# A change to a kernel

A Trainium2 kernel in Tile. Each change is traced through the code before it is run; then its result is given, and at the end why.

## The inputs

From the reference program:

~~~python
D_MODEL = 1024
BATCH = 1
SEQ = 128
DEPTH = 2
DEC_BATCH = 1
DEC_SEQ = 256
PAST_LEN = 128
GRID_W = 64
HEAD_DIM = 64
HY_CH = 256
NA_HEADS = 6
GQA_Q_HEADS = 6
GQA_KV_HEADS = 2
MIX_WIDTH = HY_CH + NA_HEADS * HEAD_DIM + GQA_Q_HEADS * HEAD_DIM
IN_WIDTH = 3 * HY_CH + 3 * NA_HEADS * HEAD_DIM + (GQA_Q_HEADS + 2 * GQA_KV_HEADS) * HEAD_DIM
D_FF = 2816
N_ADA = 9
SHORT_CONV = 3
HY_BANDS = 16
HY_EMB = 1 + 2 * HY_BANDS
HY_FILT_W = 64
HY_DECAY_TARGET = 1e-2
HY_FAST_PCT = 0.3
HY_SLOW_PCT = 1.5
NA_ROWS = 8
NA_COLS = 16
NA_QCOLS = 16
NA_KCOLS = 32
GQA_WINDOW = 128
BLK = 128
ROPE_BASE = 10000.0
EPS = 1e-6
NEG_INF = -1e30
kernel_name = "hymba_style_hyena_natten_swa_diffusion_step"
~~~

The reference program's inputs, by name, type and shape:

~~~text
x_prompt: float32 [1, 128, 1024]
x_sample: float32 [1, 256, 1024]
cache_na_k: float32 [1, 2, 128, 6, 64]
cache_na_v: float32 [1, 2, 128, 6, 64]
cache_gqa_k: float32 [1, 2, 128, 2, 64]
cache_gqa_v: float32 [1, 2, 128, 2, 64]
c: float32 [1, 1024]
c_ctx: float32 [1024]
ada_w: float32 [2, 1024, 9216]
ada_b: float32 [2, 9216]
norm_g: float32 [2, 3, 1024]
ffn_w1: float32 [2, 2, 1024, 2816]
ffn_w3: float32 [2, 2, 1024, 2816]
ffn_w2: float32 [2, 2, 2816, 1024]
w_in: float32 [2, 1024, 2560]
w_out: float32 [2, 1024, 1024]
hy_conv_w: float32 [2, 3, 768]
hy_conv_b: float32 [2, 768]
hy_filt_w1: float32 [2, 33, 64]
hy_filt_b1: float32 [2, 64]
hy_filt_w2: float32 [2, 64, 64]
hy_filt_b2: float32 [2, 64]
hy_filt_w3: float32 [2, 64, 512]
hy_freq: float32 [2, 2, 64]
hy_skip: float32 [2, 256]
na_q_g: float32 [2, 64]
na_k_g: float32 [2, 64]
na_rpb: float32 [2, 6, 15, 31]
gqa_q_g: float32 [2, 64]
gqa_k_g: float32 [2, 64]
gqa_sink: float32 [2, 6]
~~~

## The kernel

This version passes the check below. Parts that the changes do not touch are left out, as marked.

~~~python
import math
import numpy as np
import concourse.bass as bass
from concourse import mybir
F32 = mybir.dt.float32
F32R = mybir.dt.float32r
I32 = mybir.dt.int32
BF16 = mybir.dt.bfloat16
AF = mybir.ActivationFunctionType
ALU = mybir.AluOpType
P = 128
D = 1024
KD = D // P
NCTX = 128
NLAT = 256
NT = NCTX + NLAT
DEPTH = 2
D_FF = 2816
# ... lines 19 to 38 stand in the diff
LATE0 = 1
PAIRD = True
LDEL = 2
HDVE = (1, 3, 5, 7)
NADA = 9
HD = 64
NH = 6
HY = 256
# ... lines 47 to 54 left out
for _name, _w in (
    ("ada_b", DEPTH * NADA * KD), ("norm_g", DEPTH * 3 * KD), ("conv_w", DEPTH * 3 * 6), ("conv_b", DEPTH * 6),
    ("skip", DEPTH * 2), ("naq", DEPTH), ("nak", DEPTH), ("fb", 2), ("freq", 2), ("fscale", 3), ("sel", 4),
# ... lines 58 to 68 left out
def _build(ctx, tc, nc, A):
    cst = ctx.enter_context(tc.tile_pool(name="cst", bufs=1))
    rawp = ctx.enter_context(tc.tile_pool(name="rawp", bufs=NRAW))
    hip = ctx.enter_context(tc.tile_pool(name="hip", bufs=NSPL))
    lop = ctx.enter_context(tc.tile_pool(name="lop", bufs=NSPL))
    adap = ctx.enter_context(tc.tile_pool(name="adap", bufs=NADAB))
    tp = ctx.enter_context(tc.tile_pool(name="tp", bufs=NTP))
    ptp = ctx.enter_context(tc.tile_pool(name="ptp", bufs=1))
    smp = ctx.enter_context(tc.tile_pool(name="smp", bufs=16))
    psp = ctx.enter_context(tc.tile_pool(name="psp", bufs=4, space=bass.MemoryType.PSUM))
    ctx.enter_context(tc.manual_schedule())
    V, S, T = nc.vector, nc.scalar, nc.tensor
    def tt(name, dt=F32, w=388):
        return tp.tile([P, w], dt, tag="t", name=name)
    def ps(name, tag="b"):
        return psp.tile([P, 512], F32, tag=tag, name=name)
    def sm(name, w=64, dt=F32):
        t = smp.tile([P, 64], dt, tag="s", name=name)
        return t[:, :w]
    def load(src, dst):
        nc.sync.dma_start(out=dst, in_=src)
        return dst
    side = load
    def order2(nk, n, flip):
        if flip:
            return [(k, i) for i in range(n) for k in range(nk)]
        return [(k, i) for k in range(nk) for i in range(n)]
    xT = [cst.tile([P, NT], F32, name=f"xT{j}") for j in range(KD)]
    cb = cst.tile([P, 2, D], F32, name="cb")
# ... lines 98 to 104 stand in the diff
    mod = [cst.tile([P, NADA, KD, 2], F32, name=f"mod{l}") for l in range(DEPTH)]
    gsc = [cst.tile([P, 3, KD, 2], F32, name=f"gsc{l}") for l in range(DEPTH)]
    gb0 = cst.tile([P, KD], F32, name="gb0")
    junk = cst.tile([P, D], BF16, name="junk")
    mh = [cst.tile([P, 386], F32R, name=f"mh{k}") for k in range(KD)]
    ml = [cst.tile([P, 386], F32R, name=f"ml{k}") for k in range(KD)]
    accq = cst.tile([P, NT], F32, name="accq")
    ones = cst.tile([P, P], F32, name="ones")
    V.memset(ones, 1.0)
    def split(src, hi, lo):
        S.activation(hi, src, AF.Copy)
        V.tensor_tensor(lo, src, hi.bitcast(F32), op=ALU.subtract)
    jobs = []
    for l in range(DEPTH):
        for f in range(2):
            jobs += [(A["w13a"][l, f, k], 2 * MG * P) for k in range(KD)]
            jobs += [(A["w13"][l, f, m, q], KD * P) for m in range(MF - MG) for q in range(2)]
            for j in range(KD):
                jobs += [(A["w2"][l, f, j, :, a * P:b * P], (b - a) * P) for a, b in W2CUT]
            if f == 0:
                for g in (0, 1, 2, 3, 6, 5, 4):
                    if g == 6:
# ... lines 127 to 134 stand in the diff
    def issue(upto):
        while state["dma"] < min(upto, len(jobs)):
            src, n = jobs[state["dma"]]
            raw = rawp.tile([P, 1024], F32, tag="raw", name="raw")
            load(src, raw[:, :n])
            raws[state["dma"]] = raw
            state["dma"] += 1
    def ahead(upto=None):
        lim = state["cur"] + AHEAD if upto is None else upto
        while state["split"] < min(lim, len(jobs)):
            c = state["split"]
            issue(c + 1)
            raw, n = raws.pop(c), jobs[c][1]
            hi = hip.tile([P, 1024], F32R, tag="hi", name="whi")
            lo = lop.tile([P, 1024], F32R, tag="lo", name="wlo")
            split(raw[:, :n], hi[:, :n], lo[:, :n])
            splits[c] = hi, lo
            state["split"] += 1
            issue(c + NRAW)
    def get():
        b = state["cur"]
        ahead(b + 1)
        state["cur"] += 1
        return splits.pop(b)
    adaq = []
    def ada_load():
        if pend:
            u = pend.pop()
            w = adap.tile([P, D], F32, tag="ada", name="adaw")
            load(A["ada"][u], w)
            adaq.append((u, w))
    def ada_half(l, p, j, v, w):
        i, kind = divmod(p, 3)
        if kind == 1:
            dst, scale = gsc[l][:, i, j, v:v + 1], small("norm_g", (l * 3 + i) * KD + j)
        else:
            dst, scale = mod[l][:, p, j, v:v + 1], 0.5 if p in (2, 8) else 1.0
        V.tensor_tensor_reduce(
            out=junk, in0=w, in1=cb[:, v, :], scale=scale, scalar=small("ada_b", (l * NADA + p) * KD + j),
            op0=ALU.mult, op1=ALU.add, accum_out=dst,
        )
    def ada_tables(l):
        for p in (2, 8):
            t = small("ada_b", (l * NADA + p) * KD, KD)
# ... lines 179 to 188 left out
        V.tensor_tensor(t, t, g.to_broadcast([P, n, 2]), op=ALU.add)
# ... lines 190 to 208 left out
    def ada_tick(rate):
        credit[0] += 2 * rate
        while credit[0] >= 1.0:
            credit[0] -= 1.0
            ada_next()
    def need(l, p, j):
        while (l, p, j) not in done:
            ada_next()
    firsts = {}
    def chunk_load(c):
        a, b = CHUNK[c]
        n = (b - a) * P
        firsts[c] = [[tt("adw", w=NT) for _ in range(2)] for _ in range(KD)]
        for k in range(KD):
            for q in range(2):
                load(A["ada0"][q, k, :, a * P:b * P], firsts[c][k][q][:, :n])
    adm = {}
    def chunk_rows(c):
# ... lines 227 to 233 left out
        rows = tt("adr", w=NT)
        S.activation(rows[:, :n], pm[:, :n], AF.Copy)
        adm[c] = pm, rows
    def chunk_cols(c):
        a, b = CHUNK[c]
        n = b - a
        pm, rows = adm.pop(c)
# ... lines 241 to 250 left out
        done.update((0, p, j) for p in range(2) for j in range(a, b))
    def mm3(out, a, b, start, stop):
        (ah, al), (bh, bl) = a, b
        T.matmul(out, ah, bh, start=start, stop=False)
        T.matmul(out, ah, bl, start=False, stop=False)
        T.matmul(out, al, bh, start=False, stop=stop)
# ... lines 257 to 260 left out
        V.tensor_scalar(a, ss, inv, EPS, op0=ALU.mult, op1=ALU.add)
        V.tensor_scalar(r.bitcast(I32), a.bitcast(I32), 1, None, op0=ALU.logical_shift_right)
        G.tensor_scalar(r.bitcast(I32), r.bitcast(I32), -1.0, float(0x5F3759DF), op0=ALU.mult, op1=ALU.add)
        for _ in range(3):
# ... lines 265 to 269 left out
    def square_chunk(j):
        acc = accq
        sq = acc if j == 0 else tt("sq", w=NT)
        S.activation(sq, xT[j], AF.Square)
        if j:
            V.tensor_tensor(acc, acc, sq, op=ALU.add)
# ... lines 276 to 292 left out
    def stats2(r, dg=None):
        dg = spread_r(r) if dg is None else dg
        pr = ps("pr")
        T.matmul(pr[:, :NT], ones, dg, start=True, stop=True)
        R = tt("R", w=NT)
# ... lines 298 to 305 left out
    def explicit(l, i, R, ks):
        hs = [tt("h", w=NT) for _ in ks]
# ... lines 308 to 320 left out
    def update(l, p, j, py):
        need(l, p, j)
        for v, a, b in SEG:
            V.scalar_tensor_tensor(
                xT[j][:, a:b], py[:, a:b], mod[l][:, p, j, v:v + 1], xT[j][:, a:b], op0=ALU.mult, op1=ALU.add
            )
    def ffn(l, f, first, after):
# ... lines 328 to 337 left out
        PP = [ps(f"up{n}", "ab"[n % 2]) for n in range(2 * MG)]
        hk = []
        for k in range(KD):
            if first and k:
                first(k)
            hi, lo = get()
# ... lines 344 to 357 left out
            elif k == STAT[f][1]:
                R = stats2(rs)
# ... lines 360 to 387 left out
        for m in range(MG, MF):
            PQ = [ps(f"up{q}", "ab"[q]) for q in range(2)]
# ... lines 390 to 392 left out
            if m == MG:
                W = [get(), get()]
                for k in range(KD):
# ... lines 396 to 398 left out
                    if not first and 8 + k in HPLAN[f]:
                        hk += explicit(l, i, R, HPLAN[f][8 + k])
                    if PAIRD and k == LATE0:
                        late(0, PP[0], PP[1])
                ahead()
                if PAIRD or first:
                    late(m, *PQ)
                    continue
            else:
                for q in range(2):
                    W = get()
                    for k in range(KD):
                        up(q, W, k)
                    ahead()
                    if q == 0:
                        ada_tick(rate[0])
            t1 = tt("t1", w=NT)
            S.activation(t1, PQ[0][:, :NT], AF.Silu)
            V.tensor_tensor(t1, PQ[1][:, :NT], t1, op=ALU.mult)
            finish(m, t1)
            if m > MG:
                ada_tick(rate[0])
# ... lines 421 to 424 left out
        for j in range(KD):
            py = ps("dn", "a")
            for a, b in W2CUT:
                hi, lo = get()
                for k in range(a, b):
                    s = slice((k - a) * P, (k - a + 1) * P)
                    mm3(py[:, :NT], (hi[:, s], lo[:, s]), G[k], k == 0, k == MF - 1)
                if b < MF or j < DLATE:
                    ahead()
                    if b < MF and j < KD - 1:
                        ada_tick(rate[1])
            update(l, 2 if f == 0 else 8, j, py)
            after(j)
# ... lines 438 to 446 stand in the diff
        V.tensor_scalar(kq, arg, 1.0 / (2.0 * math.pi), MAGIC, op0=ALU.mult, op1=ALU.add)
        V.tensor_scalar(kq, kq, MAGIC, None, op0=ALU.subtract)
        c1 = 6.28125
        c2 = float(np.float32(0.0019350051879882812))
        c3 = 2.0 * math.pi - c1 - c2
# ... lines 452 to 458 stand in the diff
            self.feats = load(A["feats"], tt("feats", w=NT)[:33])
            load(A["sml"], sml)
            self.fw2 = load(A["fw2"], tt("fw2", w=HD))
        def load_b(self):
            self.w3 = [load(A["fw3"][:, i * HY:(i + 1) * HY], tt("w3", w=HY)) for i in range(2)]
        def load_c(self):
# ... lines 465 to 494 stand in the diff
            pt = [ps("taps") for _ in range(DEPTH)]
            rows = [slice(l * HD, (l + 1) * HD) for l in range(DEPTH)]
            c = slice(t * P, (t + 1) * P)
            for i in range(2):
                for l in range(DEPTH):
# ... lines 500 to 547 stand in the diff
        def work(budget):
            for g in list(bg):
                if budget <= 0:
                    return
                try:
                    budget -= next(g)
                except StopIteration:
                    bg.remove(g)
        def drain(g):
            while g in bg:
                try:
                    next(g)
                except StopIteration:
                    bg.remove(g)
        X = {}
        def loads():
            X["dft"] = dft = [tt(f"dft{i}", w=384 if i == 0 else HY) for i in range(7)]
            side(A["dft0"], dft[0])
            for i in range(6):
                side(A["dft1"][:, i], dft[1 + i])
        def loads2():
            X["nakg"] = side(A["rows"][l, :, 518:], tt("nakg", w=NT))
# ... lines 570 to 574 left out
        def loads3():
            X["gqg0"] = side(A["rows"][l, :, :384], tt("gqg0", w=NT))
            X["gqg1"] = side(A["rows"][l, :, 384:518], tt("gqg1", w=P + 6))
# ... lines 578 to 583 left out
        nq8 = sm("nq8", 1)
        V.tensor_scalar(nq8, small("naq", l), 0.125, None, op0=ALU.mult)
        uc, tm = {}, {}
        def conv(n):
# ... lines 588 to 590 left out
            for v, a, e in SEG:
                S.activation(
# ... lines 593 to 595 left out
            w3 = [small("conv_w", (l * 3 + q) * 6 + n) for q in range(3)]
            V.tensor_scalar(o[:, 1:386], up[:, 0:385], w3[0], small("conv_b", l * 6 + n), op0=ALU.mult, op1=ALU.add)
            for q in (1, 2):
                V.scalar_tensor_tensor(o[:, 1:386], up[:, q:q + 385], w3[q], o[:, 1:386], op0=ALU.mult, op1=ALU.add)
# ... lines 600 to 602 left out
        for grp in range(2):
            for i in range(3):
                pu[grp * 3 + i] = ps(f"hy{i}", "ab"[grp])
            for kb in range(4):
                hi, lo = get()
                for kk, i in order2(2, 3, kb == 3):
                    k = kb * 2 + kk
                    s = slice(kk * 384 + i * P, kk * 384 + (i + 1) * P)
                    mm3(pu[grp * 3 + i][:, :386], (hi[:, s], lo[:, s]), (mh[k], ml[k]), k == 0, k == KD - 1)
                ahead()
                if (grp, kb) == (0, HYS[0]):
                    rs = stats1()
                if (grp, kb) == (0, 3):
                    dg = spread_r(rs)
                ada_tick(MIXRATE[l][grp])
                if (grp, kb) == (1, HYS[1]):
                    R = stats2(rs, dg)
                if grp == 1 and kb > HYS[1]:
                    n = KD // (3 - HYS[1]) if HYS[1] != 0 else 3
                    c = kb - HYS[1] - 1
                    hn = explicit(l, 1, R, range(n * c, min(n * c + n, KD)))
                    settle(hk)
                    hk = hn
                    tm[c] = deferred(pu[c], R, "hyt")
        Y = [[None, None] for _ in range(KD)]
        def emit_y(t, src):
            Y[t] = [tt(f"yh{t}", F32R, NT), tt(f"yl{t}", F32R, NT)]
            split(src, *Y[t])
        def conv_bg():
            settle(hk)
            yield 1.0
            for n in [n for n in range(6) if n not in tm]:
                tm[n] = deferred(pu[n], R, "hyt")
                yield 0.55
            for n in range(6):
                conv(n)
                yield 1.2
# ... lines 640 to 665 stand in the diff
            nh = n // HD
            ss = sm("ss", 3 * nh)
            for t in range(3):
                q2 = tt("q2", w=NT)
                S.activation(q2[:, :n], pts[t][:, lo:lo + n], AF.Square)
                V.tensor_reduce(
                    ss[:, t * nh:(t + 1) * nh], heads(q2[:, :n]), axis=mybir.AxisListType.X, op=ALU.add
                )
            return rsqrt(ss, 3 * nh, 1.0 / HD)
        def scaled(dst, src, r, t, n):
            nh = n // HD
            V.tensor_tensor(
                heads(dst), heads(src),
                r[:, t * nh:(t + 1) * nh].rearrange("p (h o) -> p h o", o=1).to_broadcast([P, nh, HD]), op=ALU.mult,
            )
        def turn(srcs, i, name):
            pt = ps(name)
            for t in range(3):
                T.transpose(pt[:, t * P:(t + 1) * P], srcs[t][:, i * P:(i + 1) * P], ident)
            return pt
        def na_post(pts, isk):
# ... lines 687 to 695 left out
            for i in range(3):
                pt = turn(pts, i, "qkt")
                if isk:
                    S.activation(X["kTN0"][:, i * P:(i + 1) * P], pt[:, :P], AF.Copy, scale=small("nak", l))
                    S.activation(X["kTN"][i][:, P:], pt[:, P:NT], AF.Copy, scale=small("nak", l))
                else:
                    S.activation(X["qTN"][i], pt[:, :NT], AF.Copy, scale=nq8)
            if isk:
                kg = tt("kg", w=NT)
# ... lines 705 to 711 stand in the diff
            K1, K2 = kft[l][:, 0:3], kft[l][:, 3:6]
# ... lines 713 to 719 stand in the diff
                S.activation(zT[t], pz[:, :HY], AF.Copy)
# ... lines 721 to 727 stand in the diff
                else:
                    f = slice((ft - 1) * P, ft * P)
                    for n, mat in enumerate((Cl, Sl)):
                        for t in range(2):
                            T.matmul(
                                pre[:, n * HY:(n + 1) * HY], mat[t][:, f], zT[1 + t], start=(t == 0), stop=(t == 1)
                            )
                zr, zi = pre[:, :HY], pre[:, HY:]
                a, b, c, d = tt("ya", w=HY), tt("yb", w=HY), tt("yc", w=HY), tt("yd", w=HY)
                V.tensor_tensor(a, zr, K1[:, ft], op=ALU.mult)
                V.tensor_tensor(b, zi, K2[:, ft], op=ALU.mult)
                V.tensor_tensor(c, zi, K1[:, ft], op=ALU.mult)
                V.tensor_tensor(d, zr, K2[:, ft], op=ALU.mult)
                if ft < 2:
                    V.tensor_tensor(c[0:1], zi[0:1], K2[0:1, ft], op=ALU.mult)
                    V.memset(b[0:1], 0.0)
                    V.memset(d[0:1], 0.0)
                V.tensor_tensor(a, a, b, op=ALU.add)
                V.tensor_tensor(c, c, d, op=ALU.subtract)
                Yf.append((a, c))
                yield 2.0
# ... lines 749 to 755 stand in the diff
                    T.matmul(pc[:, P:NT], Yf[1 + f][0][:, cs], Cl[f], start=(f == 0), stop=False)
                    T.matmul(pc[:, P:NT], Yf[1 + f][1][:, cs], SiL[f], start=False, stop=(f == 1))
                y = tt("yhy", w=NT)
                for v, a, b in SEG:
                    zz = slice(1 + v + a, 1 + v + b)
                    V.scalar_tensor_tensor(
                        y[:, a:b], z[c][:, zz], small("skip", l * 2 + c), pc[:, a:b], op0=ALU.mult, op1=ALU.add
                    )
# ... lines 764 to 771 stand in the diff
        def hyena():
            yield from conv_bg()
# ... lines 774 to 783 stand in the diff
            pass
        def unit(kind, i, qi):
            u = Unit()
            u.kind, u.i, u.qi, u.n = kind, i, qi, 2 - qi
            return u
        def un_bias(u):
# ... lines 790 to 792 left out
                u.mask = [X["gmask"][u.qi]] * 2
        def un_norm(u):
            nm, n = u.nm, u.n
            sums, rec = nm[:, 4:4 + 2 * n], nm[:, 12:12 + 2 * n]
            if u.kind == "G":
                V.tensor_tensor(sums, sums, nm[:, 8:8 + 2 * n], op=ALU.add)
# ... lines 799 to 805 stand in the diff
                q, k0, k1 = X["qTN"][i], X["kTN0"][:, i * P:(i + 1) * P], X["kTN"][i]
            else:
                q, k0, k1 = X["qTG"][i], X["kTG0"], X["kTG"]
            u.sc = [ps("sc0"), ps("sc1")]
            o = [slice(e * HD, (e + 1) * HD) for e in range(2)]
            qs = slice((1 + u.qi) * P, (2 + u.qi) * P)
            for e in range(2):
                T.matmul(u.sc[e][:, :NT], q[o[e], qs], k1[o[e]], start=True, stop=True)
            if n == 2:
                for e in range(2):
                    T.matmul(u.sc[e][:, NT:512], q[o[e], 0:P], k0[o[e]], start=True, stop=True)
            nm = u.nm = sm("nm", 16)
            pr2 = tt("pr2", w=2 * P) if n == 2 else None
            u.pr = [[(tt("pr0", w=NT), NT)] for e in range(2)]
            if n == 2:
                for e in range(2):
                    u.pr[e].append((pr2[:, e * P:(e + 1) * P], P))
            for e in range(2):
                V.tensor_tensor_reduce(
                    out=u.pr[e][0][0], in0=u.sc[e][:, :NT], in1=u.mask[e], scale=-1.0, scalar=3.0e38, op0=ALU.add,
                    op1=ALU.min, accum_out=nm[:, e * n:e * n + 1],
                )
                if n == 2:
                    V.tensor_reduce(
                        nm[:, 2 * e + 1:2 * e + 2], u.sc[e][:, NT:512], axis=mybir.AxisListType.X, op=ALU.max,
# ... lines 831 to 835 left out
        def un_exp(u):
            nm, n = u.nm, u.n
            if n == 2:
                for e in range(2):
                    S.activation(
                        u.pr[e][1][0], u.sc[e][:, NT:512], AF.Exp, bias=nm[:, 2 * e + 1:2 * e + 2],
                        accum_out=nm[:, 5 + 2 * e:6 + 2 * e],
                    )
            for e in range(2):
                pr = u.pr[e][0][0]
                S.activation(
                    pr, pr, AF.Exp, scale=-1.0, bias=nm[:, e * n:e * n + 1], accum_out=nm[:, 4 + e * n:5 + e * n]
                )
            if u.kind == "G":
                S.activation(nm[:, 8:8 + 2 * n], nm[:, 8:8 + 2 * n], AF.Exp)
        pts2 = {}
        def un_turn(u):
            if u.qi == 0:
# ... lines 854 to 860 stand in the diff
                    T.transpose(pp[:, NT:512], u.pr[e][1][0], ident)
                w = NT if u.qi else 512
                o = e * 896 + u.qi * 512
                S.activation(PT[:, o:o + w], pp[:, :w], AF.Copy)
        def un_pv(u):
            i = u.i
            PT = pts2.pop((u.kind, i))
            py = ps("py", "a")
            vs = []
# ... lines 870 to 875 stand in the diff
                    vs.append(
                        [X["vG"][:, c], X["vcG"][:, c]]
                        + [X["vG"][:, t * P + e * HD:t * P + (e + 1) * HD] for t in (1, 2)]
                    )
            for e in range(2):
                T.matmul(py[e * HD:(e + 1) * HD, :P], vs[e][0], PT[:, e * 896 + NT:e * 896 + 512], start=True, stop=True)
            for n in range(3):
                for e in range(2):
                    T.matmul(
                        py[e * HD:(e + 1) * HD, P:NT].rearrange("p (a c) -> p a c", a=2), vs[e][1 + n],
                        PT[:, e * 768:e * 768 + 1024].rearrange("p (a c) -> p a c", a=2)[
# ... lines 887 to 891 left out
        hs = [unit(kind, i, qi) for kind in "NG" for i in range(3) for qi in range(2)]
        slot_n = [0]
        def slot():
            s = slot_n[0]
            slot_n[0] += 1
            if s == 0:
                un_bias(hs[0])
                un_bias(hs[1])
            if s + 2 < len(hs):
                un_bias(hs[s + 2])
            if s < len(hs):
                un_score(hs[s])
            if 0 <= s - 1 < len(hs):
                un_norm(hs[s - 1])
            if 0 <= s - 3 < len(hs) and hs[s - 3].qi:
                un_pv(hs[s - 3])
            if 0 <= s - 2 < len(hs):
# ... lines 909 to 916 stand in the diff
            n = nh * HD
            a = tt("ra", w=NT)
            b = tt("rb", w=NT)
            V.tensor_tensor(heads(a[:, :n]), heads(src), tab[:, 0:1].to_broadcast([P, nh, HD]), op=ALU.mult)
            sv = src.rearrange("p (h f s q) -> p h f s q", f=2, s=2, q=16)
            bv = b[:, :n].rearrange("p (h f s q) -> p h f s q", f=2, s=2, q=16)
            tv = tab[:, 1].rearrange("p (o f s q) -> p o f s q", o=1, f=2, s=2)
            for s in range(2):
                V.tensor_tensor(
                    bv[:, :, :, s], sv[:, :, :, 1 - s], tv[:, :, :, s].to_broadcast([P, nh, 2, 16]), op=ALU.mult
                )
            V.tensor_tensor(a[:, :n], a[:, :n], b[:, :n], op=ALU.add)
            return a
        qr, kr = {}, {}
        def gq_post(pts):
            r = normalise(pts, 0, 384)
            yield 1.6
            yield 0.05
            for t in range(3):
                scaled(pts[t], pts[t], r, t, 384)
                V.tensor_tensor(pts[t], pts[t], X["gqg0"], op=ALU.mult)
                yield 0.95
                if t:
                    qr[t] = rot(pts[t], 6, t)
                    yield 1.5
                else:
                    qr[t] = pts[t]
            yield 0.05
            X["qTG"] = [tt(f"qTG{i}", w=NT) for i in range(3)]
            for i in range(3):
                S.activation(X["qTG"][i], turn(qr, i, "gt")[:, :NT], AF.Copy, scale=0.125)
            yield 0.1
        def gk_post(pts):
            r = normalise(pts, 0, P)
            vG = X["vG"] = tt("vG", w=NT)
            for t in range(3):
                S.activation(vG[:, t * P:(t + 1) * P], pts[t][:, P:256], AF.Copy)
            nsnk = sm("nsnk", 18)
            snk = X["gqg1"][:, P:P + 6].rearrange("p (e i) -> p i e", e=2)
            V.tensor_scalar(nsnk[:, 0:6].rearrange("p (i e) -> p i e", e=2), snk, -1.0, None, op0=ALU.mult)
            V.tensor_copy(
                nsnk[:, 6:18].rearrange("p (m c) -> p m c", c=2),
                nsnk[:, 0:6].rearrange("p (m o) -> p m o", o=1).to_broadcast([P, 6, 2]),
# ... lines 960 to 970 left out
                yield 0.8
            nc.gpsimd.dma_start(out=A["o_gk"][l], in_=pts[0][:, :P])
            nc.gpsimd.dma_start(out=A["o_gv"][l], in_=vG[:, :P])
            yield 0.05
            pt = turn(kr, 0, "gk")
# ... lines 976 to 1032 stand in the diff
            S.activation(
                h[:, a:b], h[:, a:b], AF.Identity, scale=gsc[0][:, 0, j, v:v + 1], bias=mod[0][:, 0, j, v:v + 1]
            )
        split(h, mh[j][:, :NT], ml[j][:, :NT])
    xr = {}
    def start_x(c, R):
# ... lines 1039 to 1095 stand in the diff
            for v in range(2):
                S.activation(cb[:, v], cb[:, v], AF.Silu)
    def into(l, i):
        def run(j):
            need(l, 3 * i + 1, j)
            need(l, 3 * i, j)
            square_chunk(j)
            prep_chunk(l, i, j)
        return run
    def out(j):
        load(xT[j], A["o_x"][:, j])
# ... lines 1107 to 1110 left out
def _shape_constants():
    c = {}
    c["ident"] = np.eye(P, dtype=np.float32)
    feats = np.zeros((33, NT), np.float32)
    decay = np.zeros((P, 3, HY), np.float32)
    dft0 = np.zeros((P, 3 * P), np.float32)
    dft1 = np.zeros((P, 6, NLAT), np.float32)
    fscale = np.zeros((P, 3), np.float32)
    max_decay = math.log(1e-2) / 0.3
    min_decay = math.log(1e-2) / 1.5
    deltas = np.abs(np.linspace(min_decay, max_decay, HY, dtype=np.float32))
    bands = np.linspace(1e-4, 15, 16, dtype=np.float32)
    for L, c0 in ((NCTX, 0), (NLAT, NCTX)):
# ... lines 1124 to 1127 left out
        feats[:, c0:c0 + L] = f.T
        dec = np.exp((-t[:, None] * deltas).astype(np.float64))
        n = np.arange(L)
        th = 2.0 * np.pi * ((n[:, None] * n[None, :]) % (2 * L)) / (2 * L)
        C, Sn = np.cos(th), np.sin(th)
        Sf = Sn.copy()
        Sf[:, 0] = np.where(n % 2 == 0, 1.0, -1.0)
        Si = Sf.T
# ... lines 1136 to 1166 left out
def _na_indices():
    rows, cols = NLAT // 64, 64
    q = np.arange(NLAT)
    qr, qc = q // cols, q % cols
    lo = np.clip(qc - 8, 0, cols - 16)
# ... lines 1172 to 1176 left out
def _layout(I):
    f32 = np.float32
    a, fscale = _shape_constants()
# ... lines 1180 to 1183 left out
    X = np.concatenate([np.asarray(I["x_prompt"][0]), np.asarray(I["x_sample"][0])], 0)
# ... lines 1185 to 1204 left out
    row, col = np.arange(P)[:, None], np.arange(4)[None]
    put("sel", ((row // 64 == col // 2) & (row % 32 == col % 2)).astype(f32))
    a["sml"] = sml
    rows = np.concatenate(
# ... lines 1209 to 1217 left out
    ct = np.zeros((P, KD, 32), f32)
# ... lines 1219 to 1256 left out
def kernel(**inputs):
# ... lines 1258 to 1262 left out
    A = {}
    for name, arr in arrays.items():
        A[name] = nc.dram_tensor(name, arr.shape, mybir.dt.from_np(arr.dtype), kind="ExternalInput").ap()
    for name, shape in OUTS.items():
        A[name] = nc.dram_tensor(name, shape, F32, kind="ExternalOutput").ap()
    with tile.TileContext(nc) as tc:
        build(tc, A)
    res = run_bass_kernel_spmd(nc, [arrays], core_ids=[0]).results[0]
    X = np.asarray(res["o_x"]).transpose(1, 0, 2).reshape(D, NT).T
# ... lines 1272 to 1279 left out
~~~

## The check

Each version is built for the chip and then run in the instruction-level simulator with its race detector on. The run must end, and the outputs must be finite and agree with the reference within bounds. A version can fail by a data race, a semaphore race, a deadlock, NaN or inf, wrong values, a read of memory that it has not written, or a refusal by the build. The simulator fills memory that was never written with NaN and refuses most reads of bytes that still belong to an earlier tile. Tile gives a tile its slot at its first write; tiles of one tag take their slots in the order in which the code first writes them, while other ready work may be reordered; a deadlock over slots is found when the kernel is built.

## Change 1, to the kernel above

~~~diff
--- before.py
+++ after.py
@@ -19,20 +19,17 @@
 MF = D_FF // P
 MG = 3
 W2CUT = ((0, 8), (8, 15), (15, 22))
-NRAW = 4
+NRAW = 3
 NTP = 50
 NSPL = 4
 AHEAD = 3
 NADAB = 3
-RATE = ((0.76, 0.635), (0.63, 0.515), (0.69, 0.66), (0.065, 0))
-MIXRATE = ((0.75, 0, 0, 0), (0.45, 0, 0, 0))
-BUD = (1.55, 3.3, 1.3)
-SLOTADA = (6, 0.3, 0.0)
+RATE = ((0.8, 0.72), (0.63, 0.515), (0.69, 0.66), (0.065, 0))
+MIXRATE = ((0.75, 0, 0.5), (0.3, 0, 0.3))
+BUD = (2.0, 3.0, 1.9)
 CHUNK = ((0, 3), (3, 6), (6, 8))
-TAGS = (True, False, True)
 GA = 2
 DLATE = 8
-WLATE = False
 HYS = (1, 0)
 STAT = ((0, 2), (2, 4))
 HPLAN = ({4: (0, 1), 5: (2, 3), 6: (4, 5), 7: (6, 7)}, {4: (0, 1), 5: (2, 3), 6: (4, 5), 7: (6, 7)})
@@ -98,7 +95,7 @@
     ct = cb[:, 0, :KD * 32].rearrange("p (k o) -> p k o", o=32)
     sml = cst.tile([P, NSM], F32, name="sml")
     ident = cst.tile([P, P], F32, name="ident")
-    kft = [None, cst.tile([P, 6, HY], F32, name="kft1")]
+    kft = [cst.tile([P, 6, HY], F32, name=f"kft{l}") for l in range(DEPTH)]
     def small(name, i, n=1):
         o = SM[name][0] + i
         return sml[:, o:o + n]
@@ -127,8 +124,8 @@
                         jobs += [(A["wkv"][l, :, k * 1024:(k + 1) * 1024], 1024) for k in range(2)]
                     else:
                         jobs += [(A["win"][l, g, :, k * 768:(k + 1) * 768], 768) for k in range(4)]
-                for g in range(2):
-                    jobs += [(A["woa"][l, g, :, k * 768:(k + 1) * 768], 768) for k in (1, 2, 3, 0)]
+                for g, k in ((0, 1), (0, 2), (0, 3), (1, 1), (1, 2), (1, 3), (0, 0), (1, 0)):
+                    jobs.append((A["woa"][l, g, :, k * 768:(k + 1) * 768], 768))
                 jobs += [(A["wob"][l, :, k * 1024:(k + 1) * 1024], 1024) for k in range(2)]
     state = {"dma": 0, "split": 0, "cur": 0}
     raws, splits = {}, {}
@@ -438,9 +435,7 @@
             ahead()
             if j < KD - 2:
                 ada_tick(rate[1])
-    def sin_layer(pin, i, out):
-        fb = sm("fbm", 1)
-        V.tensor_tensor(fb, small("fb", i), small("freq", i), op=ALU.mult)
+    def sin_arg(pin, i, fb):
         arg = tt("arg", w=NT)
         S.activation(arg, pin, AF.Identity, scale=small("freq", i), bias=fb)
         kq = tt("kq", w=NT)
@@ -452,7 +447,7 @@
         for c in (c1, c2, c3):
             V.scalar_tensor_tensor(arg, kq, -c, arg, op0=ALU.mult, op1=ALU.add)
         V.tensor_scalar(arg, arg, PI_IN, -PI_IN, op0=ALU.min, op1=ALU.max)
-        S.activation(out, arg, AF.Sin)
+        return arg
     class Filters:
         def load_a(self):
             self.fw1 = load(A["fw1"], tt("fw1", w=P)[:33])
@@ -465,30 +460,33 @@
             decay = rawp.tile([P, 1024], F32, tag="raw", name="decay")
             load(A["decay"], decay[:, :3 * HY].rearrange("p (t c) -> p t c", t=3))
             self.decay = [decay[:, t * HY:(t + 1) * HY] for t in range(3)]
-            dftl = rawp.tile([P, 1024], F32, tag="raw", name="dftl")
-            load(A["dft1"][:, 0:4], dftl.rearrange("p (i c) -> p i c", i=4))
-            self.dftl = dftl
             self.dft0 = load(A["dft0"][:, 0:2 * P], tt("dft0", w=2 * P))
+            self.dftl = [load(A["dft1"][:, i], tt("dftl", w=HY)) for i in range(4)]
         def first(self):
+            S.activation(junk[:, 0:1], ones[:, 0:1], AF.Sin)
             p1 = ps("f1")
             T.matmul(p1[:, :NT], self.fw1, self.feats, start=True, stop=True)
-            self.h1 = tt("h1", w=NT)
-            sin_layer(p1[:, :NT], 0, self.h1)
+            self.fb = sm("fbm", 2)
+            V.tensor_tensor(self.fb, small("fb", 0, 2), small("freq", 0, 2), op=ALU.mult)
+            self.arg = sin_arg(p1[:, :NT], 0, self.fb[:, 0:1])
         def second(self):
+            h1 = tt("h1", w=NT)
+            S.activation(h1, self.arg, AF.Sin)
             p2 = ps("f2")
             for l in range(DEPTH):
                 r = slice(l * HD, (l + 1) * HD)
-                T.matmul(p2[r, :NT], self.fw2[r], self.h1[r], start=True, stop=True)
-            self.h2 = tt("h2", w=NT)
+                T.matmul(p2[r, :NT], self.fw2[r], h1[r], start=True, stop=True)
             self.p2 = p2
-        def second_sin(self):
-            sin_layer(self.p2[:, :NT], 1, self.h2)
             self.wsd = [tt("wsd", w=HY) for _ in range(2)]
             V.tensor_tensor(self.wsd[0], self.w3[0], self.w3[1], op=ALU.add)
             V.tensor_tensor(self.wsd[1], self.w3[1], self.w3[0], op=ALU.subtract)
+        def third(self):
+            self.arg = sin_arg(self.p2[:, :NT], 1, self.fb[:, 1:2])
+        def fourth(self):
+            self.h2 = tt("h2", w=NT)
+            S.activation(self.h2, self.arg, AF.Sin)
+            self.sd = []
         def taps(self, t):
-            if t == 0:
-                self.sd = []
             S2 = adap.tile([P, D], F32, tag="ada", name="taps")
             S2 = S2.rearrange("p (i l c) -> p i l c", i=2, l=DEPTH)
             self.sd.append(S2)
@@ -500,48 +498,36 @@
                     T.matmul(
                         pt[l][:, i * HY:(i + 1) * HY], self.h2[rows[l], c], self.wsd[i][rows[l]], start=True, stop=True
                     )
-            dec = self.decay[t].rearrange("p (o c) -> p o c", o=1)
             for l in range(DEPTH):
-                V.tensor_tensor(
-                    S2[:, :, l], pt[l].rearrange("p (i c) -> p i c", i=2), dec.to_broadcast([P, 2, HY]), op=ALU.mult
-                )
+                for i in range(2):
+                    V.tensor_tensor(S2[:, i, l], pt[l][:, i * HY:(i + 1) * HY], self.decay[t], op=ALU.mult)
             if t < 2:
                 p0 = [ps("tap0") for _ in range(DEPTH)]
                 for l in range(DEPTH):
-                    T.matmul(p0[l][0:1, :HY], self.h2[rows[l], t * P:t * P + 1], self.w3[0][rows[l]], start=True, stop=True)
-                for l in range(DEPTH):
-                    V.tensor_tensor(S2[0:1, 0, l], p0[l][0:1, :HY], self.decay[t][0:1], op=ALU.mult)
-                    V.scalar_tensor_tensor(
-                        S2[0:1, 1, l], p0[l][0:1, :HY], -1.0, self.decay[t][0:1], op0=ALU.mult, op1=ALU.mult
-                    )
-        def spectrum(self, ft):
-            if ft == 0:
-                kft[0] = ptp.tile([P, 1792], F32, tag="PT", name="kft0")[:, :6 * HY].rearrange("p (i c) -> p i c", i=6)
-            f = 0 if ft == 0 else ft - 1
-            fs = slice(f * P, (f + 1) * P)
-            if ft == 0:
-                C, Sn = [[(self.dft0[:, i * P:(i + 1) * P], 0)] for i in range(2)]
-            else:
-                C, Sn = [
-                    [(self.dftl[:, (2 * i + t) * HY:(2 * i + t + 1) * HY], 1 + t) for t in range(2)] for i in range(2)
-                ]
-            sc = small("fscale", ft)
-            for mats, which, row in ((C, 0, False), (Sn, 1, False), (Sn, 0, True)):
-                if row and ft == 2:
-                    continue
-                p = ps("kf")
-                o = p[0:1] if row else p
-                for n, (mat, t) in enumerate(mats):
                     T.matmul(
-                        o, mat[:, 0:1] if row else mat[:, fs],
-                        self.sd[t][:, which].rearrange("p l c -> p (l c)"),
-                        start=(n == 0), stop=(n == len(mats) - 1),
+                        p0[l][0:1, :HY], self.h2[rows[l], t * P:t * P + 1], self.w3[0][rows[l]], start=True, stop=True
                     )
                 for l in range(DEPTH):
-                    d = kft[l][:, (0 if which == 0 and not row else 3) + ft]
-                    S.activation(
-                        d[0:1] if row else d, o[:, l * HY:(l + 1) * HY], AF.Copy, scale=sc[0:1] if row else sc
-                    )
+                    for i in range(2):
+                        S.activation(S2[0:1, i, l], p0[l][0:1, :HY], AF.Copy, scale=-1.0 if i else 1.0)
+        def spectrum(self, ft, part):
+            which, row = ((0, False), (1, False), (0, True))[part]
+            q = 1 if part else 0
+            if ft == 0:
+                mats = [(self.dft0[:, q * P:(q + 1) * P], 0)]
+            else:
+                mats = [(self.dftl[2 * q + t][:, (ft - 1) * P:ft * P], 1 + t) for t in range(2)]
+            sc = small("fscale", ft)
+            p = ps("kf")
+            o = p[0:1] if row else p
+            for n, (mat, t) in enumerate(mats):
+                T.matmul(
+                    o, mat[:, 0:1] if row else mat, self.sd[t][:, which].rearrange("p l c -> p (l c)"),
+                    start=(n == 0), stop=(n == len(mats) - 1),
+                )
+            for l in range(DEPTH):
+                d = kft[l][:, 3 * q + ft]
+                S.activation(d[0:1] if row else d, o[:, l * HY:(l + 1) * HY], AF.Copy, scale=sc[0:1] if row else sc)
     filters = Filters()
     def mixer(l, after):
         bg = []
@@ -640,26 +626,38 @@
             for c in range(2):
                 V.tensor_tensor(uc[c][:, 1:386], uc[c][:, 1:386], uc[2 + c][:, 1:386], op=ALU.mult)
             yield 0.95
-        def project(n, kper, mid):
-            pt = [ps(f"pj{t}", "a") for t in range(3)]
-            for kb in range(KD // kper):
+        class Project:
+            def __init__(self, n, kper):
+                self.n, self.kper, self.kb = n, kper, 0
+                self.pt = [ps(f"pj{t}", "a") for t in range(3)]
+            def step(self):
+                n, kper, kb = self.n, self.kper, self.kb
                 hi, lo = get()
                 for kk, t in order2(kper, 3, kb == KD // kper - 1):
                     k = kb * kper + kk
                     s = slice(kk * n, (kk + 1) * n)
                     c = slice(t * P, (t + 1) * P)
-                    mm3(pt[t][:, :n], (mh[k][:, c], ml[k][:, c]), (hi[:, s], lo[:, s]), k == 0, k == KD - 1)
+                    mm3(
+                        self.pt[t][:, :n], (mh[k][:, c], ml[k][:, c]), (hi[:, s], lo[:, s]), k == 0, k == KD - 1
+                    )
                 ahead()
-                ada_tick(MIXRATE[l][2])
+                self.kb += 1
+            def out(self):
+                res = []
+                for t in range(3):
+                    o = tt("pj", w=NT)
+                    S.activation(o[:, :self.n], self.pt[t][:, :self.n], AF.Copy)
+                    res.append(o)
+                return res
+        def project(n, kper, budget):
+            pr = Project(n, kper)
+            for kb in range(KD // kper):
+                pr.step()
                 if kb < KD // kper - 1:
-                    mid(kb)
-            out = []
-            for t in range(3):
-                o = tt("pj", w=NT)
-                S.activation(o[:, :n], pt[t][:, :n], AF.Copy)
-                out.append(o)
-            mid(KD // kper - 1)
-            return out
+                    work(budget)
+            res = pr.out()
+            work(budget)
+            return res
         def heads(ap):
             return ap.rearrange("p (h d) -> p h d", d=HD)
         def normalise(pts, lo, n):
@@ -705,7 +703,7 @@
                 V.tensor_tensor(kg, pts[0], X["nakg"], op=ALU.mult)
                 nc.gpsimd.dma_start(out=A["o_nk"][l], in_=kg)
             yield 0.5
-        spare = ["a"]
+        spare = ["b"]
         def fft():
             Cc, Sc, SiC = (X["dft"][0][:, i * P:(i + 1) * P] for i in range(3))
             Cl, Sl, SiL = X["dft"][1:3], X["dft"][3:5], X["dft"][5:7]
@@ -713,7 +711,7 @@
             z, x0 = [uc[0], uc[1]], [uc[4], uc[5]]
             zT = [tt(f"zT{t}", w=HY) for t in range(3)]
             for t in range(3):
-                pz = ps("pz", spare[0] if TAGS[0] else "b")
+                pz = ps("pz", spare[0])
                 for c in range(2):
                     o = 1 if t == 0 else 2 + t * P
                     T.transpose(pz[:, c * P:(c + 1) * P], z[c][:, o:o + P], ident)
@@ -721,7 +719,7 @@
             yield 0.1
             Yf = []
             for ft in range(3):
-                pre = ps("zf", spare[0] if TAGS[1] else "b")
+                pre = ps("zf", spare[0])
                 if ft == 0:
                     T.matmul(pre[:, :HY], Cc, zT[0], start=True, stop=True)
                     T.matmul(pre[:, HY:], Sc, zT[0], start=True, stop=True)
@@ -749,7 +747,7 @@
             yield 0.1
             for c in range(2):
                 cs = slice(c * P, (c + 1) * P)
-                pc = ps("cv", spare[0] if TAGS[1] else "b")
+                pc = ps("cv", spare[0])
                 T.matmul(pc[:, :P], Yf[0][0][:, cs], Cc, start=True, stop=False)
                 T.matmul(pc[:, :P], Yf[0][1][:, cs], SiC, start=False, stop=True)
                 for f in range(2):
@@ -764,8 +762,6 @@
                     V.tensor_tensor(y[:, a:b], y[:, a:b], x0[c][:, zz], op=ALU.mult)
                 emit_y(c, y)
                 yield 1.8
-        def whole(kb):
-            work(BUD[0])
         def add(g, first=False):
             bg.insert(0, g) if first else bg.append(g)
             return g
@@ -774,10 +770,10 @@
             yield 0.05
             yield from fft()
         hy_it = add(hyena())
-        pq = project(384, 2, whole)
+        pq = project(384, 2, BUD[0])
         q_it = add(na_post(pq, False), True)
         loads2()
-        pk = project(384, 2, whole)
+        pk = project(384, 2, BUD[0])
         k_it = add(na_post(pk, True), True)
         loads3()
         class Unit:
@@ -799,7 +795,7 @@
             V.reciprocal(rec, sums)
             for e in range(2):
                 for c, (pr, w) in enumerate(u.pr[e]):
-                    V.tensor_scalar(pr[:, :w], pr[:, :w], rec[:, e * n + c:e * n + c + 1], None, op0=ALU.mult)
+                    nc.gpsimd.tensor_scalar(pr[:, :w], pr[:, :w], rec[:, e * n + c:e * n + c + 1], None, op0=ALU.mult)
         def un_score(u):
             i, n = u.i, u.n
             if u.kind == "N":
@@ -854,7 +850,7 @@
                 pts2[u.kind, u.i] = ptp.tile([P, 1792], F32, tag="PT", name="PT")
             PT = pts2[u.kind, u.i]
             for e in range(2):
-                pp = ps(f"pp{e}", spare[0] if TAGS[2] else "b")
+                pp = ps(f"pp{e}")
                 for kk in range(3):
                     T.transpose(pp[:, kk * P:(kk + 1) * P], u.pr[e][0][0][:, kk * P:(kk + 1) * P], ident)
                 if u.n == 2:
@@ -870,6 +866,7 @@
             for e in range(2):
                 if u.kind == "N":
                     c = slice((2 * i + e) * HD, (2 * i + e + 1) * HD)
+                    vN = X["vN"]
                     vs.append([vN[0][:, c], X["vcN"][:, c], vN[1][:, c], vN[2][:, c]])
                 else:
                     c = slice(e * HD, (e + 1) * HD)
@@ -909,8 +906,6 @@
                 un_turn(hs[s - 2])
             if s < len(hs):
                 un_exp(hs[s])
-            if s >= SLOTADA[0]:
-                ada_tick(SLOTADA[1 + l])
             work(BUD[2])
         def rot(src, nh, t):
             tab = X["rope"][:, t - 1]
@@ -976,57 +971,73 @@
             S.activation(X["kTG0"], pt[:, :P], AF.Copy)
             S.activation(X["kTG"][:, P:], pt[:, P:NT], AF.Copy)
             yield 0.1
-        pkv = project(256, 4, lambda kb: work(BUD[1]))
+        pkv = project(256, 4, BUD[1])
         gk_it = add(gk_post(pkv), True)
-        pg = project(384, 2, whole)
-        gq_it = add(gq_post(pg))
-        vN = project(384, 2, whole)
-        nc.gpsimd.dma_start(out=A["o_nv"][l], in_=vN[0])
+        pg = project(384, 2, BUD[0])
+        gq_it = add(gq_post(pg), True)
+        held = {}
+        def piece(po, g, k):
+            kb, kk = divmod(k, 2)
+            if (g, kb) not in held:
+                held[g, kb] = get()
+            hi, lo = held[g, kb]
+            for i in range(3):
+                s = slice(kk * 384 + i * P, kk * 384 + (i + 1) * P)
+                mm3(po[i][:, :NT], (hi[:, s], lo[:, s]), Y[k], k == 2, k == 1)
+            if kk:
+                del held[g, kb]
+            ahead(state["cur"] + min(AHEAD, NSPL - len(held)))
         drain(q_it)
         drain(k_it)
-        drain(hy_it)
-        def wout_block(po, n, kb, kper, run=True):
-            hi, lo = get()
-            nb = KD // kper
-            for kk, i in order2(kper, n, kb == nb - 1):
-                k = ((kb + 1) % 4 if n == 3 else kb) * kper + kk
-                s = slice(kk * n * P + i * P, kk * n * P + (i + 1) * P)
-                mm3(
-                    po[i][:, :NT], (hi[:, s], lo[:, s]), Y[k], kb == 0 and kk == 0, kb == nb - 1 and kk == kper - 1
-                )
-            if run or not WLATE:
-                ahead()
-        while slot_n[0] < 6:
+        pv = Project(384, 2)
+        for s in range(4):
             slot()
+            pv.step()
+        X["vN"] = pv.out()
+        nc.gpsimd.dma_start(out=A["o_nv"][l], in_=X["vN"][0])
+        po = [[ps(f"po{i}", "a") for i in range(3)]]
+        slot()
+        piece(po[0], 0, 2)
+        slot()
         drain(gk_it)
         drain(gq_it)
-        for _ in range(2):
+        for k in (3, 4, 5):
             slot()
-        spare[0] = "b"
-        po = [ps(f"po{i}", "a") for i in range(3)]
-        wout_block(po, 3, 0, 2)
-        while slot_n[0] < len(hs):
+            piece(po[0], 0, k)
             slot()
-        wout_block(po, 3, 1, 2)
-        while slot_n[0] < len(hs) + 3:
-            slot()
-        wout_block(po, 3, 2, 2)
-        wout_block(po, 3, 3, 2, False)
-        for i in range(3):
-            update(l, 5, i, po[i])
-            after(i)
+        slot()
+        piece(po[0], 0, 6)
+        slot()
+        spare[0] = "a"
+        po.append([ps(f"po{i}", "b") for i in range(3)])
+        piece(po[1], 1, 2)
+        slot()
+        for g, k in ((1, 3), (0, 7), (1, 4), (1, 5), (1, 6), (1, 7)):
+            piece(po[g], g, k)
+            work(BUD[2])
+            ada_tick(MIXRATE[l][2])
+        drain(hy_it)
+        for g in range(2):
+            for k in range(2):
+                piece(po[g], g, k)
+            for i in range(3):
+                update(l, 5, 3 * g + i, po[g][i])
+                after(3 * g + i)
+        po = [ps(f"po{i}", "ab"[i]) for i in range(2)]
+        for kb in range(2):
+            hi, lo = get()
+            for kk, i in order2(4, 2, kb == 1):
+                k = kb * 4 + kk
+                s = slice((kk * 2 + i) * P, (kk * 2 + i + 1) * P)
+                mm3(po[i][:, :NT], (hi[:, s], lo[:, s]), Y[k], k == 0, k == KD - 1)
+            if kb == 0:
+                ahead()
+                ada_tick(MIXRATE[l][2])
+        for i in range(2):
+            update(l, 5, 6 + i, po[i])
+            after(6 + i)
             if i == 0:
                 ahead()
-        for g, n, kper in ((1, 3, 2), (2, 2, 4)):
-            po = [ps(f"po{i}", "b" if g == 1 else "ab"[i]) for i in range(n)]
-            for kb in range(KD // kper):
-                wout_block(po, n, kb, kper, kb < KD // kper - 1)
-                ada_tick(MIXRATE[l][3])
-            for i in range(n):
-                update(l, 5, 3 * g + i, po[i])
-                after(3 * g + i)
-                if i == 0:
-                    ahead()
     def start_h(j):
         h = xr[j]
         for v, a, b in SEG:
@@ -1039,57 +1050,62 @@
         xr[c] = tt("xr", w=NT)
         V.tensor_tensor(xr[c], xT[c], R, op=ALU.mult)
     def start(j, mid=False):
+        F = filters
         if mid:
             if j in (1, 4):
                 chunk_rows((j + 2) // 3)
             return
         if j == 0:
-            F = filters
             F.load_a()
-            for c in range(KD // 2):
+            F.load_b()
+            for c in range(KD):
                 load(A["xT"][:, c], xT[c])
-            F.load_b()
-            for c in range(KD // 2, KD):
-                load(A["xT"][:, c], xT[c])
+            load(A["ct"], ct)
+            load(A["ident"], ident)
             F.load_c()
-            load(A["ident"], ident)
-            load(A["ct"], ct)
             chunk_load(0)
             issue(2)
             F.first()
-            for c in range(3):
+            for c in range(4):
                 square_chunk(c)
             F.second()
-            F.second_sin()
-            for c in range(3, KD):
+            square_chunk(4)
+            F.third()
+            for c in range(5, KD):
                 square_chunk(c)
+            F.fourth()
             S.activation(ct[:, :, 0:2], ct[:, :, 0:2], AF.Silu)
+            F.taps(0)
             r = stats1()
-            for t in range(3):
-                F.taps(t)
+            F.taps(1)
+            F.taps(2)
+            chunk_load(1)
             ada_tables(0)
-            chunk_load(1)
-            F.spectrum(0)
+            F.spectrum(0, 0)
+            F.spectrum(0, 1)
+            F.spectrum(0, 2)
             R = stats2(r)
-            start_x(0, R)
             ahead(1)
-            F.spectrum(1)
-            start_x(1, R)
             chunk_rows(0)
-            F.spectrum(2)
+            for c in range(3):
+                start_x(c, R)
+            F.spectrum(1, 0)
             chunk_cols(0)
+            F.spectrum(1, 1)
             start_h(0)
             start_h(1)
             ahead(2)
-            issue(3)
+            issue(4)
             chunk_load(2)
-            for c in range(2, KD):
+            for c in range(3, KD):
                 start_x(c, R)
             return
         if j in (2, 5):
             chunk_cols((j + 1) // 3)
         if j + 1 < KD:
             start_h(j + 1)
+        if j < 4:
+            F.spectrum(*((1, 2), (2, 0), (2, 1))[j - 1])
         if j == 6:
             load(A["crow"], cb)
         elif j == 7:
~~~

### Trace

1. Hunks in order.
 - Constants: `NRAW` 4→3; `RATE`, `MIXRATE` (now three entries per layer), `BUD` retuned; `SLOTADA`, `TAGS`, `WLATE` removed.
 - `kft[0]` moves from the `PT` slot into `cst`.
 - `woa` job order becomes interleaved.
 - `sin_layer` splits into `sin_arg` plus a separate Sin.
 - `Filters`: `dftl` moves from `raw` to four `t` tiles; new stages `third`, `fourth`, `spectrum(ft, part)`; the tap-0 rows lose their decay factor.
 - `Project` class; `fft` and `un_turn` tags; normalising multiply on GpSimd; `X["vN"]`.
 - Tail of `mixer` rewritten with `piece`, `held`, `po`.
 - `start` reordered; spectrum pieces move to j = 1..3.

2. SBUF space. Bytes per partition: xT 12288, cb 8192, ident 512, kft 12288, mod 1152, gsc 384, gb0 32, junk 2048, mh and ml 24704, accq 1536, ones 512, raw 3·4096 = 12288, hi and lo 32768, ada 12288, tp 50·1552 = 77600, PT 7168, smp 4096. Sum 209856. `sml` has 259 columns from the printed names, 1036 bytes: 210892. Rounding to 32 bytes adds 384 (mh, ml), 800 (tp) and 20 (sml): 212096. The usable space is about 212,800. It fits by about 700 bytes, provided lines 58 to 68 add no more names. Net growth is 6144 − 4096 = 2048.

3. Three raw slots. `decay` takes one, `issue(2)` the other two. The next raw is job 2, from `issue(c + NRAW)` with c = 0 inside `ahead(1)`. `F.taps(2)`, the last reader of decay, precedes it, and the split of job 0 has been emitted too. `ahead(2)` then brings job 3, with job 0 free. Steady state holds c+1, c+2, c+3: three. Closed.

4. Sin path. `self.fb` is two columns, written before `self.fb[:, 0:1]` is a bias; `sml` is loaded in `load_a`. `w3` is loaded by `load_b` before `second` forms `wsd`. `h2` is written in `fourth`, before `taps(0)`, which also follows `self.sd = []`. The warm-up Sin reads `ones`, which is memset. Closed.

5. Do the tap-0 rows stay right without decay? Previously row 0 was p0·decay[0]. Now it is ±p0. `dec = np.exp((-t[:, None] * deltas)...)`, so the factor is 1 where t[0] = 0. Tiles 0 and 1 hold position 0 of the two lengths. The line defining t, and the store into `decay`, are left out. With the usual grid from 0 the values match; this remains a small doubt.

6. `spectrum`. Part 0 gives q = 0, parts 1 and 2 give q = 1, destination 3q + ft, as before. The row part uses `mat[:, 0:1]`; for ft = 1 the slice begins at column 0, so it is the same column. Calls: (0,0),(0,1),(0,2),(1,0),(1,1) at j = 0, then (1,2),(2,0),(2,1). (2,2) was skipped before as well. Each row part follows its full write. Complete before any mixer reads `kft`.

7. Slots kept by late spectrum. `sd[1]`, `sd[2]` hold two of three `ada` slots through j = 3. Would an `ada_load` block the sync queue? The ada products read `cb`, which receives `crow` only at j = 6, and the printed part of j < 4 calls no ada load. Lines 344 to 357 are left out. PSUM: `PP` takes three banks of "b" and `kf` the fourth. `pm` of `chunk_rows(1)` is a possible fifth if the mid call came before j = 1's spectrum; its tag and the order of that call are left out. By the names, `start(1)` runs before mid 1, and `chunk_cols(1)` in `start(2)` retires `pm` before `spectrum(2, 0)`. No printed line breaks it.

8. `t` slots in `start`. At `chunk_load(2)`: chunk 0's 16 have been read by `chunk_rows(0)`; live are 16 of chunk 1, 4 dftl, R and a few xr. Adding 16 and the remaining xr reaches about 43 of 50. Closed.

9. Job order against `get`. Calls to `piece`: (0,2),(0,3) take block (0,1); (0,4),(0,5) take (0,2); (0,6) takes (0,3); (1,2) takes (1,1); (1,3) and (0,7) use held blocks; (1,4) takes (1,2); (1,6) takes (1,3); then (0,0), (1,0), then wob. This equals the new list. Accumulation starts at k == 2 and stops at k == 1 in both groups.

10. Is `Y[k]` written first? Unit s−3 with qi = 1 reaches `un_pv` at slots 4, 6, 8, 10, 12, 14. Slot 4 precedes piece k = 2, slot 6 k = 3, slot 8 k = 4, slot 10 k = 5, slot 12 k = 6, slot 14 k = 7. `drain(hy_it)` precedes k = 0 and 1. The GQA drains follow slot 5, before slot 6 scores the first "G". `X["vN"]` is set before slot 4's first `un_pv`. Ordered.

11. Split slots. `ahead(state["cur"] + min(AHEAD, NSPL - len(held)))`: held 1 allows 3 waiting, held 2 allows 2; the total is 4 = `NSPL`. With (0,3) and (1,1) held, two wait. After (1,3) releases (1,1), one new split enters. Even if it took (0,3)'s slot, the next PE work, piece (0,7), frees it without needing that split. No cycle.

12. PSUM in the tail. Slots 0..3: pv three "a"; sc two and pp two "b", then `un_exp` ends sc before `work`. From slot 4: po[0] three "a" plus py. fft on "b" until `spare[0] = "a"`, set before po[1] takes three "b"; any fft tile after that would use the fourth "a", the same one py uses in turn. fft tiles do not cross a yield. The final pair starts after both groups' updates. At most four per tag.

13. GpSimd multiply: `pr` and `rec` are both SBUF, one input and a pointer scalar, same partitions; consumers are the transposes, which Tile orders. As to memory it is legal, since PSUM, which the Trainium skill's PSUM page denies to GpSimd, is not involved.

14. `t` slots in the mixer: hyena may now overlap attention, holding dft, zT, Yf beside masks and probabilities. Loads in lines 570 to 583 are left out, so the total cannot be formed; this is the main remaining risk.

15. Weighing: no printed line yields a fault. The riskiest new access is the read of `Y[k]` in `piece`, closed by `slot()` before each piece and `drain(hy_it)`. Residual doubts are slot pressure in tp, which would be a deadlock at build, and the dropped decay factor. The forecast is a pass.

Verdict before the run: it passes the check (chance of passing: 76 in 100).

### Result

The version passed the check. It also gave the right result on a Trainium2 chip.

## Why change 1 passed

A near version deadlocked:

~~~text
DeadlockException: Deadlock detected!
Tile PT_4243 (needed by I-4249, InstActivation from kernel.py::862) is waiting for a slot of tag 'PT' (without tag= or offset=, a tile's tag is its name) of pool 'ptp' (bufs=1); all of that tag's slots are held by kft0_356.
Tile gk_4262 (needed by I-4263, InstMatmult from kernel.py::684) is waiting for a slot of tag 'b' of pool 'psp' (bufs=4); all of that tag's slots are held by pp0_4244, pp1_4250, sc0_4226, sc1_4227.
If the tiles on a line above must be live at the same time, raise bufs= for their tag or give some of them another tag.
  line 1286, in kernel: with tile.TileContext(nc) as tc:
~~~

From that version to this one:

~~~diff
--- before.py
+++ after.py
@@ -20,5 +20,5 @@
 MG = 3
 W2CUT = ((0, 8), (8, 15), (15, 22))
-NRAW = 4
+NRAW = 3
 NTP = 50
 NSPL = 4
@@ -96,5 +96,5 @@
     sml = cst.tile([P, NSM], F32, name="sml")
     ident = cst.tile([P, P], F32, name="ident")
-    kft = [None, cst.tile([P, 6, HY], F32, name="kft1")]
+    kft = [cst.tile([P, 6, HY], F32, name=f"kft{l}") for l in range(DEPTH)]
     def small(name, i, n=1):
         o = SM[name][0] + i
@@ -512,6 +512,4 @@
                         S.activation(S2[0:1, i, l], p0[l][0:1, :HY], AF.Copy, scale=-1.0 if i else 1.0)
         def spectrum(self, ft, part):
-            if kft[0] is None:
-                kft[0] = ptp.tile([P, 1792], F32, tag="PT", name="kft0")[:, :6 * HY].rearrange("p (i c) -> p i c", i=6)
             which, row = ((0, False), (1, False), (0, True))[part]
             q = 1 if part else 0
~~~

The version holds because `kft[0]` has its own memory: `kft = [cst.tile([P, 6, HY], F32, name=f"kft{l}") for l in range(DEPTH)]`.

The riskiest place is the single `PT` slot (`ptp`, `bufs=1`). Change 1 moves `drain(hy_it)` from before the attention slots to after them. Layer 0's `fft` reads `K1, K2 = kft[l][:, 0:3], kft[l][:, 3:6]`, so those reads may now be emitted after slot 2. At slot 2, `un_turn(hs[0])` takes `PT` and writes it with `S.activation(PT[:, o:o + w], pp[:, :w], AF.Copy)`.

The near version still placed `kft0` under tag `PT` inside `spectrum`. Its message names `PT_4243` waiting while `kft0_356` holds all slots. `gk_4262` waits on tag `b`, held by `pp0`, `pp1`, `sc0` and `sc1`. Those `pp` tiles cannot retire because their copy needs `PT`, and the `fft` reads that would free `kft0` come later in the program.

The kernel before the change shared the slot too, but `drain(hy_it)` ran before the first `slot()`, so every `kft0` read preceded the first `PT` write.

The trace in hindsight. The pass was reached without the central reason. Step 1 records that `kft[0]` leaves the `PT` slot, and step 2 counts its 6144 bytes, but no step asks why. Step 12 checks PSUM tags only, and no step follows `ptp` past the moved `drain(hy_it)`.

One step is false in a detail that does not change the outcome. Step 3 says that the steady state of the raw slots holds c+1, c+2 and c+3, but `issue(c + NRAW)` stops at `state["dma"] < min(upto, len(jobs))`, so with `NRAW = 3` the last job issued is c+2: the three slots hold c, c+1 and c+2 until the split of c is done. The sums of step 2 recount to 209856 and 212096, leaving about 700.

Steps 5, 7 and 14 rest partly on left-out lines, and so does step 2's limit on `sml`. The pass settles the space, the slot pressure in `tp` and, within the check's bounds, the dropped decay factor. The correct chip run agrees on values.

To carry over. When a change delays draining a generator past code that takes a slot with `bufs=1`, list every tile of that tag and check that the last read of the earlier tile is still emitted before the next tile's first write.
